# A change to a kernel

A Trainium2 kernel in Tile. Each change is traced through the code before it is run; then its result is given, and at the end why.

## The inputs

From the reference program:

~~~python
D_MODEL = 1024
BATCH = 1
SEQ = 1024
DEPTH = 2
HEAD_DIM = 64
ATTN_HEADS = 8
ATTN_KV_HEADS = 2
ATTN_GROUP = ATTN_HEADS // ATTN_KV_HEADS
WINDOW = 128
ATTN_BLOCK = 128
ROPE_THETA = 10000.0
RET_HEADS = 4
RET_DK = 64
RET_DV = 64
RET_CHUNK = 128
GLA_HEADS = 4
GLA_DK = 32
GLA_DV = 64
GLA_CHUNK = 64
GLA_GATE_RANK = 16
GLA_GATE_NORMALIZER = 16.0
EPS = 1e-6
ATTN_W = ATTN_HEADS * HEAD_DIM
RET_W = RET_HEADS * RET_DV
GLA_W = GLA_HEADS * GLA_DV
D_MIX = ATTN_W + RET_W + GLA_W
IN_SIZES = (
    ATTN_HEADS * HEAD_DIM, ATTN_KV_HEADS * HEAD_DIM, ATTN_KV_HEADS * HEAD_DIM, ATTN_W,
    RET_HEADS * RET_DK, RET_HEADS * RET_DK, RET_HEADS * RET_DV, RET_W,
    GLA_HEADS * GLA_DK, GLA_HEADS * GLA_DK, GLA_HEADS * GLA_DV, GLA_W,
    GLA_GATE_RANK,
)
D_IN = sum(IN_SIZES)
IN_SPLITS = [int(s) for s in np.cumsum(IN_SIZES)[:-1]]
kernel_name = "hymba_style_swa_retention_gla_hybrid"
_drawn_inputs = setup_inputs
def setup_inputs(seed: int = 0) -> dict:
    key = jax.random.key(seed)
    ks = jax.random.split(key, 16)
    f32 = jnp.float32
    x = jax.random.normal(ks[0], (BATCH, SEQ, D_MODEL), f32)
    c = jax.random.normal(ks[1], (BATCH, D_MODEL), f32)
    positions = jnp.broadcast_to(jnp.arange(SEQ, dtype=jnp.int32)[None, :], (BATCH, SEQ))
    w_mod = jax.random.normal(ks[2], (DEPTH, D_MODEL, 3 * D_MODEL), f32) * (0.5 * D_MODEL ** -0.5)
    b_mod = jax.random.normal(ks[3], (DEPTH, 3 * D_MODEL), f32) * 0.01
    pre_norm_gain = 1.0 + 0.02 * jax.random.normal(ks[4], (DEPTH, D_MODEL), f32)
    post_norm_gain = 1.0 + 0.02 * jax.random.normal(ks[5], (DEPTH, D_MODEL), f32)
    w_in = jax.random.normal(ks[6], (DEPTH, D_MODEL, D_IN), f32) * (D_MODEL ** -0.5)
    attn_sinks = 0.5 * jax.random.normal(ks[7], (DEPTH, ATTN_HEADS), f32)
    gla_gate_w = jax.random.normal(ks[8], (DEPTH, GLA_GATE_RANK, GLA_HEADS * GLA_DK), f32) * (GLA_GATE_RANK ** -0.5)
    gla_gate_b = 0.01 * jax.random.normal(ks[9], (DEPTH, GLA_HEADS * GLA_DK), f32)
    gla_norm_gain = 1.0 + 0.02 * jax.random.normal(ks[10], (DEPTH, GLA_DV), f32)
    w_out = jax.random.normal(ks[11], (DEPTH, D_MIX, D_MODEL), f32) * (D_MIX ** -0.5)
    return {"x": x, "c": c, "positions": positions, "w_mod": w_mod, "b_mod": b_mod,
            "pre_norm_gain": pre_norm_gain, "post_norm_gain": post_norm_gain, "w_in": w_in,
            "attn_sinks": attn_sinks, "gla_gate_w": gla_gate_w, "gla_gate_b": gla_gate_b,
            "gla_norm_gain": gla_norm_gain, "w_out": w_out}
def setup_inputs(seed=0):
    import zlib
    import numpy as np
    out = dict(_drawn_inputs(seed))
    spreads = {}
    factors = {'b_mod': 2.88,
     'pre_norm_gain': 3.588,
     'post_norm_gain': 6.445,
     'attn_sinks': 22.73,
     'gla_gate_b': 8.0,
     'gla_norm_gain': 8.0}
    for name, (base, spread) in spreads.items():
        noise = np.random.default_rng([zlib.crc32(name.encode()), seed]).standard_normal(out[name].shape)
        drawn = base * np.exp(spread * noise) if base else spread * noise
        out[name] = __import__('jax').numpy.asarray(drawn.astype(out[name].dtype))
    for name, factor in factors.items():
        out[name] = (out[name] * factor).astype(out[name].dtype)
    return out
~~~

## The kernel

This version passes the check below. Parts that the changes do not touch are left out, as marked.

~~~python
import math
from contextlib import ExitStack
import numpy as np
import concourse.bass as bass
import concourse.tile as tile
from concourse import bass_utils, mybir
from concourse._compat import with_exitstack
F32 = mybir.dt.float32
F32R = mybir.dt.float32r
I32 = mybir.dt.int32
AF = mybir.ActivationFunctionType
ALU = mybir.AluOpType
AX = mybir.AxisListType
P = 128
D = 1024
S = 1024
DEPTH = 2
NT = S // P
NP_ = NT // 2
KT = D // P
EPS = 1e-6
# ... lines 22 to 39 left out
PLACES = {0: (0, 0, 272), 1: (0, WIDE, 256), 2: (0, WIDE + SLOT, 272)}
PLACES.update({3 + i: (1, i * SLOT, 256) for i in range(4)})
PLAIN = 2
SW = dict(W00=6, T1=3, W11=4, W10=5, T2=2, T3=0, T4=1)
# ... lines 44 to 46 left out
    PLACE.append(dict(gg=_w, rg=5, rq=6, rk=_w, rv=5, gqk=6, gv=_w, kv=5, aq0=6, aq1=_w, ag0=5, ag1=_w,
                      o0=_t[0], o1=_t[1], o2=5, o3=6))
LOG_CLAMP = -24.0
def host_constants():
# ... lines 51 to 56 left out
    freq = np.concatenate([rope, ret]).astype(f)
# ... lines 58 to 78 left out
def trunk(ctx: ExitStack, tc: tile.TileContext, ins, cst, out):
    nc = tc.nc
    V, A, G, T = nc.vector, nc.scalar, nc.gpsimd, nc.tensor
    x_in, c_in, pos_in, w_mod, b_mod, pre_g, post_g, w_in, sinks, gw_in, gb_in, gn_in, w_out, w_ga, w_last, w_m0 = [
        ins[n] for n in _INS
    ]
    cp = ctx.enter_context(tc.tile_pool(name="const", bufs=1))
    bp = ctx.enter_context(tc.tile_pool(name="big", bufs=1))
    gp = ctx.enter_context(tc.tile_pool(name="work", bufs=2))
    ps = ctx.enter_context(tc.tile_pool(name="psum", bufs=3, space=bass.MemoryType.PSUM))
    dr = ctx.enter_context(tc.tile_pool(name="dram", bufs=1, space=bass.MemoryType.DRAM))
    uid = [0]
    def nm(s):
        uid[0] += 1
        return f"{s}_{uid[0]}"
    def mod_stage():
        return gp.tile([P, 512], F32, tag="sm8", name=nm("ms"), bufs=BMOD)
    def t2(dt=F32):
        return gp.tile([P, 512], dt, tag="t2", name=nm("t2"), bufs=B2)
    def t1(dt=F32):
        return gp.tile([P, 256], dt, tag="t1", name=nm("t1"), bufs=B1)
    def stage():
        return gp.tile([P, 512], F32, tag="st", name=nm("st"), bufs=BST)
    def small(w, dt=F32):
        return gp.tile([P, w], dt, tag="sm", name=nm("sm"), bufs=BS)
    def scores(name):
        t = gp.tile([P, 528], F32, tag="smx", name=nm(name), bufs=SMB)
        return t[:, 0:516].rearrange("p (h q) -> p h q", h=4)
    def mm():
        return ps.tile([P, 512], F32, tag="mm", name=nm("mm"), bufs=MMB)
    def aux(dt=F32):
        return ps.tile([P, 512], dt, tag="aux", name=nm("aux"), bufs=8 - MMB)
    def f(ap):
        return ap.bitcast(F32)
    arenas = [bp.tile([P, 2 * WIDE + SLOT], F32R, name="arena0")]
    def place(i):
        n, o, w = PLACES[i]
        return arenas[n][:, o:o + 2 * KT * w].rearrange("p (a k n) -> p a k n", a=2, k=KT)
    def both(x, y):
        return bass.AP(x.tensor, x.offset, [x.ap[0], (y.offset - x.offset, 2), (1, 256)])
    def eng(k):
        return G if EN[k] == "G" else V
    def copy(k, dst, src):
        if EN[k] == "A":
            A.activation(dst, src, AF.Copy)
# ... lines 124 to 132 left out
    def mult(dst, lhsT, rhs, start, stop, cost=None):
# ... lines 134 to 146 left out
    def transp(dst, src, idn):
        T.transpose(dst, src, idn)
        clk[0] += 0.056 if src.dtype == F32R else 0.109
    def lat(key, l):
        return L[key + "@1"] if l and key + "@1" in L else L[key]
    def job(gen):
        jobs.append([clk[0], None, gen])
    def flag(name, lat=0.0):
        flags[name] = clk[0] + lat
# ... lines 156 to 180 left out
    def await_flag(name):
        while name not in flags or flags[name] > clk[0]:
            pump()
            if name in flags and flags[name] <= clk[0]:
                break
            rs = [r for r in map(ready, jobs) if r is not None]
            if name in flags:
                rs.append(flags[name])
            assert rs, name
            clk[0] = max(clk[0], min(rs))
    def cload(name, dt=F32, eng=nc.sync):
        a = cst[name]
        t = cp.tile(list(a.shape), dt, name="c_" + name)
        eng.dma_start(t, a)
        return t
# ... lines 196 to 206 stand in the diff
    V.memset(mhalf, -0.5)
    xs = dr.tile([NT, P, D], F32, name="xs")
    mixS = dr.tile([NT, P, 2, KT, P], F32, name="mixS")
    mixF = dr.tile([NT, P, KT, P], F32, name="mixF")
    aoS = dr.tile([NT, P, 4, P], F32, name="aoS")
    sgS = dr.tile([NT, P, 256], F32, name="sgS")
    srS = dr.tile([NT, P, 256], F32, name="srS")
    tabS = dr.tile([2, 2, 32, S], F32, name="tabS")
    tabA = dr.tile([4, 32, 2, S], F32, name="tabA")
    tab = cp.tile([P, 2, S], F32, name="tab")
    modc = {}
    modg = {}
    def mod_rows(l, j, eng=nc.sync):
        rows = t1()[0:16, 0:P]
        eng.dma_start(rows[0:8, :], b_mod[l:l + 1, j * D:(j + 1) * D].rearrange("o (k p) -> (o k) p", p=P))
        eng.dma_start(rows[8:16, :], pre_g[l:l + 1, :].rearrange("o (k p) -> (o k) p", p=P))
        return rows
    def mod_rows_t(rows, pool=aux):
        pr = pool()
        transp(pr[:, 0:16], rows, ident[0:16, 0:16])
        rc = small(16)
        V.tensor_copy(rc, pr[:, 0:16])
        return rc
    def mod_cols(l, j, hh, pm, rc):
        res = modc[(l, j)]
        ks = slice(4 * hh, 4 * hh + 4)
        if j == 0:
            V.tensor_tensor(res[:, ks], pm[:, 0:4], rc[:, ks], ALU.add)
        else:
            col = small(4)
            V.tensor_tensor(col, pm[:, 0:4], rc[:, ks], ALU.add)
            V.scalar_tensor_tensor(res[:, ks], col, 1.0, rc[:, 8 + 4 * hh:12 + 4 * hh], ALU.add, ALU.mult)
    def mod_tile(l, j):
        modc[(l, j)] = cp.tile([P, KT], F32, name=nm(f"mod{j}"), tag=f"mod{j}")
    def mod_third(l, j):
        if j < 2:
            mod_tile(l, j)
            rows = mod_rows(l, j)
            yield lat("mod1", l)
            rc = mod_rows_t(rows)
        else:
            res = cp.tile([P, D], F32, name=nm("modg"), tag="modg")
            modg[l] = res
        for hh in range(2):
            c0 = j * D + 512 * hh
            acc = gp.tile([P, 512], F32, tag="acc", name=nm("acc"), bufs=1)
            if j == 2:
                G.memset(acc, 0.0)
                nc.sync.dma_start(acc[0:1, :], b_mod[l:l + 1, c0:c0 + 512])
            for k in range(KT):
# ... lines 257 to 262 left out
                yield lat("mod2", l)
            yield lat("mod3", l)
            pm = aux()
            if j < 2:
                for b in range(4):
                    mult(pm[:, b:b + 1], acc[:, b * P:(b + 1) * P], ones[:, 0:1], True, True)
                mod_cols(l, j, hh, pm, rc)
                if j == 0:
                    flag(("modh", l, hh), lat("mod4", l))
            else:
                mult(pm, allones, acc, True, True)
                gain = mod_stage()
                nc.sync.dma_start(gain, post_g[l:l + 1, 512 * hh:512 * hh + 512].to_broadcast((P, 512)))
                V.tensor_tensor(res[:, 512 * hh:512 * hh + 512], pm, gain, ALU.mult)
            yield lat("mod5", l)
        flag(("mod", l, j), lat("mod6", l))
    def mod_all(l, js, after=None):
        if after is not None:
            yield (0.0, after)
        for j in js:
            yield from mod_third(l, j)
    sincos = cp.tile([P, NT, 2, 64], F32, name="sincos")
    TWO_PI = 2.0 * math.pi
    def cw_consts(scale):
        rest = TWO_PI
        cs = []
        for _ in range(4):
            e = math.floor(math.log2(abs(rest))) if rest else 0
            q = 2.0 ** (e - 10)
            v = math.floor(rest / q) * q
            cs.append(v)
            rest -= v
# ... lines 295 to 301 stand in the diff
        V.tensor_tensor(ang.rearrange("p (t k) -> p t k", t=NT), posf.unsqueeze(2).to_broadcast((P, NT, 64)),
                        freq.unsqueeze(1).to_broadcast((P, NT, 64)), ALU.mult)
        yield
        V.tensor_scalar(nn, ang, 1.0 / (TWO_PI * 4096.0), MAGIC, ALU.mult, ALU.add)
        yield
        V.tensor_scalar(nn, nn, MAGIC, None, ALU.subtract)
        yield
        for cv in cw_consts(4096.0):
            V.scalar_tensor_tensor(ang, nn, -cv, ang, ALU.mult, ALU.add)
            yield
        V.tensor_scalar(n2, ang, 1.0 / TWO_PI, MAGIC, ALU.mult, ALU.add)
        yield
        V.tensor_scalar(n2, n2, MAGIC, None, ALU.subtract)
        yield
        for i, cv in enumerate(cw_consts(1.0)):
            V.scalar_tensor_tensor(red, n2, -cv, red if i else ang, ALU.mult, ALU.add)
            yield
        V.tensor_scalar(red, red, PIF, -PIF, ALU.min, ALU.max)
        yield
        rv = red.rearrange("p (t k) -> p t k", t=NT)
        sn, cs = sincos[:, :, 0, :], sincos[:, :, 1, :]
        A.activation(cs, rv, AF.Sin, scale=0.5)
        A.activation(sn, rv, AF.Sin)
        yield
        V.scalar_tensor_tensor(cs, cs, -2.0, cs, ALU.mult, ALU.mult)
        yield
        V.tensor_scalar(cs, cs, 1.0, None, ALU.add)
    def tables_T():
        tbs = []
        for i in range(2):
            yield L["tt1"] if i == 0 else L["tt2"]
            pt = aux()
            for t in range(4):
                transp(pt[:, t * P:(t + 1) * P], sincos[:, 4 * i + t].rearrange("p s k -> p (s k)"), ident)
            tb = t2()
            A.activation(tb, pt, AF.Copy, scale=0.125)
            ts = slice(512 * i, 512 * i + 512)
            nc.sync.dma_start(tabS[:, :, :, ts].rearrange("s c k n -> (s c k) n"), tb)
            tbs.append(tb)
        yield L["tt3"]
        for b in range(4):
            nc.sync.dma_start(tab[32 * b:32 * b + 32], tabS[:, 1].rearrange("s k n -> k s n"))
        flag("tab", L["tt6"])
        for i in range(2):
            for h in range(4):
                yield L["tt4"]
                for j in range(2):
                    nc.sync.dma_start(tabA[h, :, j, 512 * i:512 * i + 512], tbs[i][64 * j:64 * j + 32])
    gnc = cp.tile([P, DEPTH], F32, name="gnc")
# ... lines 351 to 353 left out
    def convert():
        conv, st = flying.pop(0)
        conv(*st)
    def loader(l):
        while queue or flying:
            if queue:
                n, issue, conv = queue.pop(0)
                while flying and sum(len(s) for _, s in flying) + n > LAG + 1:
                    convert()
                flying.append((conv, issue()))
                yield lat("ld1", l)
            else:
                convert()
                yield lat("ld2", l)
        loading[0] = False
    loading = [False]
    def drain():
        while queue:
            n, issue, conv = queue.pop(0)
            while flying and sum(len(s) for _, s in flying) + n > LAG + 1:
                convert()
            flying.append((conv, issue()))
        while flying:
            convert()
    def request(l, n, issue, conv):
        queue.append((n, issue, conv))
        if not loading[0]:
            loading[0] = True
            job(loader(l))
# ... lines 383 to 385 left out
    class Paced:
        def __init__(self, issue, conv):
            self.parts, self.todo, self.out = (issue, conv), list(range(4)), []
        def issue(self):
            kc = self.todo.pop(0)
            self.out.append((kc, self.parts[0](kc)))
        def convert(self):
            kc, st = self.out.pop(0)
            self.parts[1](kc, *st)
    def load(l, name, first=None):
        if l >= DEPTH:
# ... lines 397 to 399 left out
        def issue(kc):
            st = stage().rearrange("p (k n) -> p k n", k=2)
            dma("lw", st, sv[:, 2 * kc:2 * kc + 2, :])
            return (st,)
        def conv(kc, st):
            wt = unit(l, name)
            hi, lo = (wt[:, a, 2 * kc:2 * kc + 2, 0:256] for a in range(2))
            if name[0] == "o" and kc == 3:
                A.activation(hi, st, AF.Copy, scale=gnc[:, l:l + 1])
                V.scalar_tensor_tensor(lo, st, gnc[:, l:l + 1], f(hi), ALU.mult, ALU.subtract)
            else:
                if first:
                    A.activation(hi, st, AF.Copy)
                else:
                    copy(f"whi{kc}", hi, st)
                e = G if first == "AG" or name[0] == "o" and kc == 2 else eng(f"wlo{kc}")
                e.tensor_tensor(lo, st, f(hi), ALU.subtract)
            if kc == 3:
                if name == "gg" and not first:
                    gt = wt[:, :, :, 256:272]
                    st = t1()
# ... lines 421 to 429 left out
    def sw(name):
        n, o, _ = PLACES[SW[name]]
# ... lines 432 to 436 left out
    def sw_split(name, k, st, key):
        w = sw(name)
        copy("sh" + key, w[:, 0, k], st)
        eng("sl" + key).tensor_tensor(w[:, 1, k], st, f(w[:, 0, k]), ALU.subtract)
    def sw_diff(dst, i, k, x, y):
        if i and k > 1:
            V.scalar_tensor_tensor(dst, x, gnc[:, DEPTH - 1:DEPTH], y, ALU.mult, ALU.subtract)
        else:
            eng("sd").tensor_tensor(dst, x, y, ALU.subtract)
    def sw_first(name):
        def conv(k, x, y=None):
            if y is not None:
                sw_diff(x, 0, k, x, y)
            if name[0] == "W" and name[1] == "1" and k > 1:
                w, g = sw(name), gnc[:, DEPTH - 1:DEPTH]
                A.activation(w[:, 0, k], x, AF.Copy, scale=g)
                V.scalar_tensor_tensor(w[:, 1, k], x, g, f(w[:, 0, k]), ALU.mult, ALU.subtract)
            else:
                sw_split(name, k, x, f"w{k}")
            if k == 3:
                flag(("sw", name))
        for k in range(4):
            if name == "T1":
                request(DEPTH - 1, 2, lambda k=k: (sw_load(k, 0, 1), sw_load(k, 0, 0)), lambda *s, k=k: conv(k, *s))
            else:
                i, j = int(name[1]), int(name[2])
                request(DEPTH - 1, 1, lambda k=k: (sw_load(k, i, j),), lambda *s, k=k: conv(k, *s))
    def sw_second():
        drain()
        for k in range(4):
# ... lines 467 to 469 left out
            eng("sd").tensor_tensor(s2, s3, s2, ALU.add)
            sw_split("T2", k, s2, "t2")
# ... lines 472 to 474 left out
            yield L["sw1"]
        for name in ("T2", "T3", "T4"):
            flag(("sw", name))
    PASSES = ((0, 0), (1, 0), (0, 1))
    def accum(dst, lhs_of, rhs_of, ks=range(KT)):
        q = 0
        for a, b in PASSES:
            for k in ks:
                mult(dst, lhs_of(a, k), rhs_of(b, k), q == 0 and ks[0] == 0, q == 3 * len(ks) - 1 and ks[-1] == KT - 1)
# ... lines 484 to 486 left out
    def project(dst, l, t, w, n=256, ks=range(KT)):
        if ks[-1] == KT - 1:
            await_flag(("hT", l, t))
        c = slice((t % 2) * P, (t % 2) * P + P)
        h = hT[(l, t // 2)]
        accum(dst, lambda a, k: h[:, a, k, c], lambda b, k: w[:, b, k, 0:n], ks)
    def project_T(pm, l, hf, w, c):
        h0, h1 = hT[(l, 2 * hf)], hT[(l, 2 * hf + 1)]
        accum(pm.rearrange("p (s n) -> p s n", s=2), lambda a, k: w[:, a, k, c:c + P],
              lambda b, k: both(h0[:, b, k, :], h1[:, b, k, :]))
    def project_P(pm, l, p, w, c):
        h = hT[(l, p)]
        accum(pm, lambda a, k: w[:, a, k, c:c + P], lambda b, k: h[:, b, k, 0:256])
    def rstd_of(ss, w, scale, eps):
        r = small(w)
        if isinstance(eps, float):
            V.tensor_scalar(r, ss, scale, eps, ALU.mult, ALU.add)
        else:
            V.scalar_tensor_tensor(r, ss, scale, eps, ALU.mult, ALU.add)
        G.tensor_tensor(r, r, mhalf[:, :w], ALU.pow)
        return r
    def rstd2(ss):
        sst = small(1)
        V.tensor_tensor(sst, ss[:, 0:1], ss[:, 1:2], ALU.add)
        return rstd_of(sst, 1, 1.0 / D, EPS)
    hT = {}
    def squares(xt, to):
        ss = small(2)
        for j in range(2):
            A.activation(to[j], xt[j], AF.Square, accum_out=ss[:, j:j + 1])
        return ss
    def pre(l, t, xt, xn=None):
        p, tt = divmod(t, 2)
        if tt == 0:
            hT[(l, p)] = place(TOK[l][p])
        h = hT[(l, p)]
        junk = [t2(), t2()]
        r = rstd2(squares(xt, junk))
        xn = xn or junk
        for j in range(2):
            if EN[f"xn{j}"] == "A":
                A.activation(xn[j], xt[j], AF.Copy, scale=r)
            else:
                V.tensor_scalar(xn[j], xt[j], r, None, ALU.mult)
        yield lat("pre1", l)
        for j in range(2):
            yield (0.0, ("modh", l, j))
            x = aux()
            at = [x[:, i * P:(i + 1) * P] for i in range(4)]
            for k in range(4):
                transp(at[k], xn[j][:, k * P:(k + 1) * P], ident)
            hf = t2()
            for k in range(4):
                kt = 4 * j + k
                ks = slice(k * P, (k + 1) * P)
                gain, shift = modc[(l, 1)][:, kt:kt + 1], modc[(l, 0)][:, kt:kt + 1]
                if EN[f"mod{j}"] == "A":
                    A.activation(hf[:, ks], at[k], AF.Identity, scale=gain, bias=shift)
                else:
                    V.tensor_scalar(hf[:, ks], at[k], gain, shift, ALU.mult, ALU.add)
            hv = hf.rearrange("p (k n) -> p k n", k=4)
            hi = h[:, 0, 4 * j:4 * j + 4, tt * P:(tt + 1) * P]
            lo = h[:, 1, 4 * j:4 * j + 4, tt * P:(tt + 1) * P]
            A.activation(hi, hv, AF.Copy)
            eng(f"hlo{j}").tensor_tensor(lo, hv, f(hi), ALU.subtract)
        flag(("hT", l, t), 3.0)
    def pre_first(t, xt):
        yield L["pf3"] + L["pf2"] * (t - 4)
        yield from pre(0, t, xt, xt)
    def mix_tile(dt=F32R):
        return gp.tile([P, 2, KT, P], dt, tag="mx", name=nm("mx"), bufs=2)
# ... lines 558 to 570 stand in the diff
        for t in range(4):
# ... lines 572 to 585 stand in the diff
        posr = gp.tile([8, P], F32, tag="t1", name="posr", bufs=B1)
        V.tensor_copy(posr, pos_i)
        pposf = aux()
        transp(pposf[:, 0:8], posr, ident[0:8, 0:8])
        V.tensor_copy(posf, pposf[:, 0:8])
        more(1)
        A.activation(th0, c_nat, AF.Tanh, scale=0.5)
# ... lines 593 to 612 stand in the diff
            hT[(0, p)] = place(TOK[0][p])
        def products(b, ts):
            for t in ts:
                h = hT[(0, t // 2)]
# ... lines 617 to 675 stand in the diff
    causal = cload("causal")
    mask2 = cload("mask2", I32)
    curmask = cload("curmask", I32)
    rmask = cload("rmask")
    hmask = cload("hmask")
# ... lines 681 to 689 stand in the diff
        gat.append(gp.tile([P, NT * P], F32R, tag="kT1", name=nm("gaT"), bufs=1)[:, 0:512])
        G.memset(f(gat[-1]), 1.0)
    stR = cp.tile([P, 2, P], F32, name="stR")
    stG = cp.tile([P, 4, 64], F32, name="stG")
    stC = cp.tile([P, 64], F32, name="stC")
    gz = {}
    def gla_tiles():
        for b in range(2):
            z_ = mix_tile(F32).rearrange("p a k q -> p (a k q)")
            G.memset(z_, 0.0)
            if b == 0:
                gz["kx"] = z_[:, 0:1024].rearrange("p (s c q) -> p s c q", s=4, c=2)
                gz["kd"] = z_[:, 1024:1792].rearrange("p (s q) -> p s q", s=3)
            else:
# ... lines 704 to 714 stand in the diff
    for l in range(DEPTH):
        c = slice(P * l, P * l + P)
        for r in (0, 16, 32):
            nc.sync.dma_start(gwf[r:r + 16, c], gw_in[l])
        nc.sync.dma_start(gwf[48:50, c], gb_in[l:l + 1, :].to_broadcast((2, P)))
    gwv = gwf.rearrange("p (l n) -> p l n", l=2)
    G.tensor_copy(gwt, gwv)
    G.tensor_tensor(gwt[32:49], gwv[32:49], f(gwt[32:49]), ALU.subtract)
    def rotary(dst, src, nh, t, kind):
        s4 = src.rearrange("p (h c k) -> p h c k", h=nh, c=2)
        sn = sincos[:, t, 0, kind * 32:kind * 32 + 32]
        cs = sincos[:, t, 1, kind * 32:kind * 32 + 32]
        b = gp.tile([P, 256], F32, tag="tr", name=nm("tr"), bufs=1)
        b4 = b[:, 0:nh * 64].rearrange("p (h c k) -> p h c k", h=nh, c=2)
        d4 = dst.rearrange("p (h c k) -> p h c k", h=nh, c=2)
        V.tensor_tensor(d4, s4, cs.unsqueeze(1).unsqueeze(1).to_broadcast((P, nh, 2, 32)), ALU.mult)
        snb = sn.unsqueeze(1).to_broadcast((P, nh, 32))
        V.tensor_tensor(b4[:, :, 0, :], s4[:, :, 1, :], snb, ALU.mult)
        V.tensor_tensor(b4[:, :, 1, :], s4[:, :, 0, :], snb, ALU.mult)
        V.tensor_tensor(d4[:, :, 0, :], d4[:, :, 0, :], b4[:, :, 0, :], ALU.subtract)
        V.tensor_tensor(d4[:, :, 1, :], d4[:, :, 1, :], b4[:, :, 1, :], ALU.add)
    def new_kv():
        kv.clear()
        kv["kT"] = [gp.tile([P, NT * P], F32R, tag=f"kT{a}", name=nm("kT"), bufs=1) for a in range(2)]
        kv["v"] = {}
    def split(hi, lo, src):
        A.activation(hi, src, AF.Copy)
        V.tensor_tensor(lo, src, f(hi), ALU.subtract)
    def split_later(mq, q, name):
        yield lat("aq6", name[1])
        for j in range(2):
            split(mq[:, 0, j], mq[:, 1, j], q[j])
        flag(name, lat("aq2", name[1]))
    def attn_kv(l, t, pk):
        kr = t1()[:, 0:P]
        v = kv["v"]
        v[t] = gp.tile([P, P], F32, tag="va", name=nm("va"), bufs=VDB)
        A.activation(v[t], pk[:, 128:256], AF.Copy)
        rotary(kr, pk[:, 0:128], 2, t, 0)
        yield lat("kv1", l)
        pt = aux()
        transp(pt[:, 0:P], kr, ident)
        split(kv["kT"][0][:, t * P:(t + 1) * P], kv["kT"][1][:, t * P:(t + 1) * P], pt[:, 0:P])
        flag(("kT", l, t), lat("kv2", l))
    def attn_rot(l, hf, g, w_):
        sn, cs = t2(), t2()
        for s, d in ((0, sn), (1, cs)):
            nc.sync.dma_start(d, tabA[:, :, s, 512 * hf:512 * hf + 512].rearrange("h k n -> (h k) n"))
        u, w = [t2(), t2()], [t2(), t2()]
        for c in range(2):
            pm = mm()
            project_T(pm, l, hf, w_, c * P)
# ... lines 767 to 769 left out
        V.tensor_tensor(u[0], u[0], w[0], ALU.subtract)
        V.tensor_tensor(u[1], u[1], w[1], ALU.add)
        q = w
        for j in range(2):
            A.activation(q[j], u[j], AF.Copy)
# ... lines 775 to 778 left out
        kv[(hf, g)] = mq
        job(split_later(mq, q, ("q", l, hf, g)))
    def attn_run(l):
        for hf in range(2):
            for g in range(2):
                for t in range(4 * hf, 4 * hf + 4):
                    yield (lat("aq7" if hf else "aq1", l), ("q", l, hf, g))
                    yield (0.0, ("kT", l, t))
                    job(attn_q(l, t, g, kv[(hf, g)]))
    def attn_q(l, t, g, q):
        sm = scores("smx")
        V.tensor_copy(sm[:, :, 128], sink8[:, l, 4 * g:4 * g + 4])
        if t == 0:
            G.memset(sm[:, :, 0:128], -1e30)
        else:
            vd = gp.tile([P, P], F32, tag="vd", name=nm("vd"), bufs=3)
            G.tensor_tensor(vd, kv["v"][t], kv["v"][t - 1], ALU.subtract)
        pss = [aux(), aux()]
# ... lines 797 to 805 left out
        if t % 4 == 3:
            flag(("s", l, t // 4, g))
        for r in range(2):
# ... lines 809 to 812 left out
            V.copy_predicated(sv, curmask.unsqueeze(1).to_broadcast((P, 2, P)), pv[:, :, n // P - 1, :])
        mx = small(4)
        V.tensor_reduce(mx, sm, AX.X, ALU.max, negate=True)
        sums = small(4)
        for h in range(4):
            A.activation(sm[:, h, :], sm[:, h, :], AF.Exp, bias=mx[:, h:h + 1],
                         accum_out=sums[:, h:h + 1])
        rs = small(4)
        V.reciprocal(rs, sums)
        eng("pn").tensor_tensor(sm[:, :, 0:128], sm[:, :, 0:128], rs.unsqueeze(2).to_broadcast((P, 4, P)), ALU.mult)
        yield lat("aq3", l)
        pp = aux()
        for h in range(4):
            transp(pp[:, h * P:(h + 1) * P], sm[:, h, 0:128], ident)
        pf = t2()
        copy("pf0", pf, pp)
        parts = [(kv["v"][max(t - 1, 0)], pf)]
        if t > 0:
            pr = t2()
            G.affine_select(h4(pr), h4(pf), [[0, 4], [1, P]], ALU.is_ge, 0.0, base=0, channel_multiplier=-1)
# ... lines 833 to 860 left out
        ss = small(4)
# ... lines 862 to 874 left out
        A.activation(th, pg, AF.Tanh, scale=0.5)
# ... lines 876 to 902 left out
        A.activation(e, e, AF.Exp, scale=-1.0)
        A.activation(e, e, AF.Ln, bias=1.0)
# ... lines 905 to 1023 left out
        pm = mm()
# ... lines 1025 to 1096 left out
        pm = mm()
# ... lines 1098 to 1100 left out
        A.activation(yg, pm, AF.Square, accum_out=ss[:, nh:nh + 1])
# ... lines 1102 to 1127 left out
    def finish(l, t, ss, yg, r=None):
        r = rstd2(ss) if r is None else r
        xt = [t2(), t2()]
# ... lines 1131 to 1162 left out
    class Pair:
# ... lines 1164 to 1195 left out
        def late(self):
# ... lines 1197 to 1213 left out
        def summed(yg, bank, s, ss, nh, c=slice(0, 512)):
# ... lines 1215 to 1318 left out
    def layer(l):
# ... lines 1320 to 1353 left out
        for p in range(NP_):
            last = p == NP_ - 1
# ... lines 1356 to 1394 left out
        def do_gv(p):
            for t in (2 * p, 2 * p + 1):
                pm = mm()
                project(pm[:, 0:256], l, t, used(l, "gv"))
                vs[t] = t1()
                copy("gv", vs[t], pm[:, 0:256])
                if t % 2:
                    job(gla_core(l, p, qks[p], (vs[t - 1], vs[t])))
                pump()
            if p == NP_ - 1:
                load(l, "aq1")
        def do_kv(p):
            if p == 0:
                new_kv()
            for t in (2 * p, 2 * p + 1):
                pk = mm()
                project(pk[:, 0:256], l, t, used(l, "kv"))
                job(attn_kv(l, t, pk))
# ... lines 1413 to 1425 left out
        job(attn_run(l))
        mx = {}
        def rows(d, hf, *i):
            return d[(slice(4 * hf, 4 * hf + 4), slice(None)) + i].rearrange("t p q -> p t q")
        def gate(g, hf, kk, pm):
            k = 2 * g + kk
            th = t2()
            A.activation(th, pm, AF.Tanh, scale=0.5)
            V.scalar_tensor_tensor(th, th, 1.0, pm, ALU.add, ALU.mult)
            for t in range(4 * hf, 4 * hf + 4):
                yield (0.0, ("ao", l, t, g))
            ao = t2()
            dma("lao", ao.rearrange("p (t q) -> p t q", t=4), rows(aoS, hf, k))
            yield lat("ag1", l)
            V.scalar_tensor_tensor(ao, th, 0.5, ao, ALU.mult, ALU.mult)
            mh, ml = t2(F32R), t2(F32R)
# ... lines 1442 to 1444 left out
            if l == DEPTH - 1:
                t0 = max(PLAIN - 4 * hf, 0)
                if t0 < 4:
                    dma("sm0", rows(mixF, hf, k)[:, t0:4], tiles(ao, slice(t0, 4)))
                ts = slice(0, min(t0 + 1, 4)) if t0 else slice(0, 4, 2)
            copy("mg", tiles(mh, ts), tiles(ao, ts))
            eng("mgl").tensor_tensor(tiles(ml, ts), tiles(ao, ts), tiles(f(mh), ts), ALU.subtract)
            for a, m in ((0, mh), (1, ml)):
                dma(f"sm{a}", rows(mixS, hf, a, k)[:, ts], tiles(f(m), ts))
            for t in range(4 * hf, 4 * hf + 4):
                flag(("mix1", l, t, k), lat("lay1", l))
        for hf in range(2):
            for g in range(2):
                attn_rot(l, hf, g, used(l, f"aq{g}"))
                pump()
                if hf:
                    if l == DEPTH - 1 and g == 0:
                        sw_first("W00")
                    else:
                        load(l, ("o3", "ag1")[g])
        for hf in range(2):
            for g in range(2):
                for kk in range(2):
                    pm = mm()
                    project_T(pm, l, hf, used(l, f"ag{g}"), kk * P)
                    job(gate(g, hf, kk, pm))
                    pump()
                if hf and not g:
                    if l == DEPTH - 1:
# ... lines 1474 to 1476 left out
            if not hf:
                if l == DEPTH - 1:
# ... lines 1479 to 1483 left out
        if l == DEPTH - 1:
# ... lines 1485 to 1488 left out
        for t in range(NT - 2):
            mx[t + 1] = load_mix(l, t + 1)
            ss = small(2)
            yg = [t2(), t2()]
            for nh in range(2):
                y_half(l, t, nh, mx[t], ss, yg[nh])
            job(finish(l, t, ss, yg))
            pump()
        hold = {}
        for t in range(NT - 2, NT):
            if t + 1 < NT:
                mx[t + 1] = load_mix(l, t + 1)
            hold[t] = (mx[t], small(2), [t2(), t2()])
            y_half(l, t, 0, hold[t][0], hold[t][1], hold[t][2][0])
        load(l + 1, "gg")
        for t in range(NT - 2, NT):
            r = None
            if t == NT - 1:
                r = y_last(l, hold[t][0], hold[t][1], hold[t][2][1])
            else:
                y_half(l, t, 1, hold[t][0], hold[t][1], hold[t][2][1])
            job(finish(l, t, hold[t][1], hold[t][2], r))
            pump()
        load(l + 1, "rg")
        load(l + 1, "rq")
    new_ga()
# ... lines 1515 to 1521 stand in the diff
    while jobs:
        clk[0] = max(clk[0], min(r for r in map(ready, jobs) if r is not None))
# ... lines 1524 to 1530 stand in the diff
FIXED = ("PE", "Activation", "DVE", "Pool", "SP")
_INS = ["x", "c", "positions", "w_mod", "b_mod", "pre_norm_gain", "post_norm_gain", "w_in", "attn_sinks",
        "gla_gate_w", "gla_gate_b", "gla_norm_gain", "w_out", "w_ga", "w_last", "w_m0"]
def kernel(**inputs):
    import concourse.bacc as _bacc
    nc = _bacc.Bacc("TRN2", target_bir_lowering=False, num_devices=1, dynamic_dma_scratch_size=1024)
    arrays, ins, cst = {}, {}, {}
    heads = np.arange(512).reshape(2, 4, 64).transpose(1, 0, 2).reshape(-1)
    icols, orows = np.arange(D_IN), np.arange(D)
    icols[AG:AG + 512], orows[0:512] = AG + heads, heads
# ... lines 1541 to 1544 left out
    def blocks(a, starts, n):
        return np.stack([a[:, :, c:c + n].reshape(-1, KT, P, n).transpose(0, 2, 1, 3) for c in starts], 1)
    inputs["w_in"] = blocks(w_in, [c for _, c in UNITS[:NIN]], 256)
    inputs["w_ga"] = blocks(w_in, [GA], 16)[:, 0]
    inputs["w_out"] = blocks(w_out, [c for _, c in UNITS[NIN:]], 256)[:DEPTH - 1]
    inputs["w_last"] = w_out[DEPTH - 1].reshape(KT, P, 2, 512).transpose(2, 0, 1, 3)
    inputs["w_m0"] = np.asarray(inputs["w_mod"])[0, :, :2 * D].reshape(P, KT, 2, KT, P).transpose(3, 0, 1, 2, 4)
    inputs["w_mod"] = np.asarray(inputs["w_mod"]).reshape(DEPTH, P, KT, 3, 2, 512).transpose(0, 3, 4, 1, 2, 5)
# ... lines 1553 to 1560 left out
    out = nc.dram_tensor("out_0_dram", (1, S, D), F32, kind="ExternalOutput").ap()
# ... lines 1562 to 1566 left out
~~~

## The check

Each version is built for the chip and then run in the instruction-level simulator with its race detector on. The run must end, and the outputs must be finite and agree with the reference within bounds. A version can fail by a data race, a semaphore race, a deadlock, NaN or inf, wrong values, a read of memory that it has not written, or a refusal by the build. The simulator fills memory that was never written with NaN and refuses most reads of bytes that still belong to an earlier tile. Tile gives a tile its slot at its first write; tiles of one tag take their slots in the order in which the code first writes them, while other ready work may be reordered; a deadlock over slots is found when the kernel is built.

## Change 1, to the kernel above

~~~diff
--- before.py
+++ after.py
@@ -196,11 +196,8 @@
     c_nat = small(8)
     nc.sync.dma_start(c_nat, c_in.rearrange("o (p k) -> p (o k)", p=P))
     ident = cload("ident", eng=A)
-    ones = cload("ones", eng=A)
-    allones = ones[:, 0:1].to_broadcast((P, P))
     pos_i = gp.tile([8, P], I32, tag="t1", name="posi", bufs=B1)
     A.dma_start(pos_i, pos_in.rearrange("o (t p) -> (o t) p", p=P))
-    freq = cload("freq", eng=A)
     c_act = cp.tile([P, 8], F32, name="c_act")
     th0 = small(8)
     mhalf = cp.tile([P, 4], F32, name="mhalf")
@@ -295,7 +292,7 @@
         return [v * scale for v in cs]
     MAGIC = 1.5 * 2.0 ** 23
     posf = small(8)
-    def tables():
+    def tables(freq):
         PIF = float(np.nextafter(np.float32(math.pi), np.float32(0)))
         tmp = mix_tile(F32).rearrange("p a k q -> p (a k q)").rearrange("p (i n) -> p i n", i=4)
         ang, nn, n2, red = (tmp[:, i] for i in range(4))
@@ -558,13 +555,17 @@
     def x_pair():
         xm = mix_tile(F32).rearrange("p a k q -> p (a k q)")
         return [xm[:, 1024 * i:1024 * i + 1024] for i in range(2)]
+    late = []
     def first_stage():
         for j in range(2):
             mod_tile(0, j)
         shift, gain = modc[(0, 0)], modc[(0, 1)]
-        rws = [mod_rows(0, j, A) for j in range(2)]
+        rows = t1()[0:24, 0:P]
+        A.dma_start(rows[0:16, :], b_mod[0:1, 0:2 * D].rearrange("o (k p) -> (o k) p", p=P))
+        A.dma_start(rows[16:24, :], pre_g[0:1, :].rearrange("o (k p) -> (o k) p", p=P))
         w = place(PLACE[0]["gg"])
         low = t1()[:, 0:128].rearrange("p (k n) -> p k n", k=KT)
+        freq = cload("freq", eng=A)
         A.dma_start(low, w_ga[0])
         xk = [gp.tile([P, D], F32, tag=f"kT{t}", name=nm("xk"), bufs=1) for t in range(2)]
         xe = xk + x_pair()
@@ -572,14 +573,15 @@
             nc.sync.dma_start(xe[t], x_in[0, t * P:(t + 1) * P, :])
         wm = bp.tile([P, 4 * SLOT], F32, tag="arena1", name="wm").rearrange("p (b k n) -> p b k n", b=KT, k=KT)
         gg, rg = load(0, "gg", "AG"), load(0, "rg", "AV")
+        gg.issue()
         for b in range(KT):
             for i in range(2):
                 nc.sync.dma_start(wm[:, b, 4 * i:4 * i + 4], w_m0[b, :, 4 * i:4 * i + 4].rearrange("p k j n -> p k (j n)"))
-            if b in (0, 2, 4, 5):
+            if b in (1, 3, 4):
                 gg.issue()
         for _ in range(4):
             rg.issue()
-        sin = tables()
+        sin = tables(freq)
         def more(n):
             for _ in range(n):
                 next(sin, None)
@@ -593,20 +595,23 @@
         V.scalar_tensor_tensor(c_act, th0, 1.0, c_nat, ALU.add, ALU.mult)
         V.tensor_scalar(c_act, c_act, 0.5, None, ALU.mult)
         more(2)
-        rc = [mod_rows_t(r_) for r_ in rws]
+        pr = aux()
+        transp(pr[:, 0:24], rows, ident[0:24, 0:24])
+        rc = small(24)
+        V.tensor_copy(rc, pr[:, 0:24])
         base = small(8)
-        V.tensor_scalar(base, rc[1][:, 0:8], 1.0, None, ALU.add)
+        V.tensor_scalar(base, rc[:, 8:16], 1.0, None, ALU.add)
         sel = small(1)
         V.tensor_reduce(sel, ident[:, 0:97:32], AX.X, ALU.add)
-        more(1)
         for t in range(4):
-            ss = squares([xe[t][:, 512 * j:512 * j + 512] for j in range(2)], [t2(), t2()])
-            r = rstd2(ss)
-            if t == 0:
+            ss = small(1)
+            A.activation(wm[:, KT - 1, 4 * (t % 2):4 * (t % 2) + 4].rearrange("p k n -> p (k n)"), xe[t], AF.Square, accum_out=ss)
+            r = rstd_of(ss, 1, 1.0 / D, EPS)
+            if t == 3:
                 A.activation(w[:, 0, :, 256:272], low, AF.Copy)
                 V.tensor_tensor(w[:, 1, :, 256:272], low, f(w[:, 0, :, 256:272]), ALU.subtract)
-            more(2)
             V.tensor_scalar(xe[t], xe[t], r, None, ALU.mult)
+        gg.convert()
         acc = [aux() for _ in range(4)]
         pm = aux()
         for p in range(2):
@@ -617,59 +622,64 @@
                 c = slice((t % 2) * P, (t % 2) * P + P)
                 for i, (x, y) in enumerate(((0, 0), (0, 1), (1, 0))):
                     mult(acc[t][:, 0:272], h[:, x, b, c], w[:, y, b, 0:272], b == 0 and i == 0, b == KT - 1 and i == 2)
-        for b in range(KT):
-            last = b == KT - 1
-            at = mm()
+        def turn(b):
+            at = [mm(), mm()]
             for t in range(4):
-                transp(at[:, t * P:(t + 1) * P], xe[t][:, b * P:b * P + P], ident)
+                transp(at[t // 2][:, t % 2 * P:t % 2 * P + P], xe[t][:, b * P:b * P + P], ident)
             for k in range(KT):
                 g = k % 4
                 mult(pm[32 * g:32 * g + 32, 0:256], c_act[:, k:k + 1].to_broadcast((P, 32)), wm[:, b, k], k < 4, k > 3, 0.11)
+            return at
+        at = turn(0)
+        for b in range(KT):
             row = t1()
             A.activation(row, pm[:, 0:256], AF.Copy)
-            if b and not last:
-                products(b - 1, (0, 1))
+            if b:
+                products(b - 1, (0,))
             c0 = 256 + 2 * b
             for j in range(2):
                 mult(pm[:, c0 + j:c0 + j + 1], row[:, j * P:(j + 1) * P], sel, True, True)
-            V.scalar_tensor_tensor(gain[:, b:b + 1], pm[:, c0 + 1:c0 + 2], base[:, b:b + 1], rc[1][:, 8 + b:9 + b],
+            V.scalar_tensor_tensor(gain[:, b:b + 1], pm[:, c0 + 1:c0 + 2], base[:, b:b + 1], rc[:, 16 + b:17 + b],
                                    ALU.add, ALU.mult)
-            V.tensor_tensor(shift[:, b:b + 1], pm[:, c0:c0 + 1], rc[0][:, b:b + 1], ALU.add)
-            hf = t2()
-            hv, av = (y.rearrange("p (s n) -> p s n", s=2) for y in (hf, at))
-            hi, lo = (both(hT[(0, 0)][:, a, b, 0:256], hT[(0, 1)][:, a, b, 0:256]) for a in range(2))
-            if last:
-                A.activation(hi, av, AF.Identity, scale=gain[:, b:b + 1], bias=shift[:, b:b + 1])
-                V.tensor_scalar(hf, at, gain[:, b:b + 1], shift[:, b:b + 1], ALU.mult, ALU.add)
-            else:
-                A.activation(hf, at, AF.Identity, scale=gain[:, b:b + 1], bias=shift[:, b:b + 1])
-                A.activation(hi, hv, AF.Copy)
-            V.tensor_tensor(lo, hv, f(hi), ALU.subtract)
+            V.tensor_tensor(shift[:, b:b + 1], pm[:, c0:c0 + 1], rc[:, b:b + 1], ALU.add)
+            for p in range(2):
+                hf = t1()
+                hi, lo = (hT[(0, p)][:, a, b, 0:256] for a in range(2))
+                if p:
+                    V.tensor_scalar(hf, at[p][:, 0:256], gain[:, b:b + 1], shift[:, b:b + 1], ALU.mult, ALU.add)
+                    V.tensor_copy(hi, hf)
+                else:
+                    A.activation(hf, at[p][:, 0:256], AF.Identity, scale=gain[:, b:b + 1], bias=shift[:, b:b + 1])
+                    A.activation(hi, hf, AF.Copy)
+                V.tensor_tensor(lo, hf, f(hi), ALU.subtract)
             if b:
-                products(b - 1, range(4) if last else (2, 3))
-            if b % 2 == 0:
+                products(b - 1, (1, 2, 3))
+            if b < KT - 1:
+                at = turn(b + 1)
+            if b in (0, 2, 4):
                 gg.convert()
-            if b == 0:
-                more(2)
-            elif b == 1:
+            if b < 6:
                 more(1)
-            elif b == 2:
-                more(2)
-                A.activation(th0, c_nat, AF.Tanh, scale=0.5)
         arenas.append(bp.tile([P, 4 * SLOT], F32R, tag="arena1", name="arena1"))
         for _ in range(4):
             rg.convert()
         products(KT - 1, range(4))
+        x6 = gp.tile([P, D], F32, tag="kT0", name=nm("xk"), bufs=1)
+        for t, xt in zip(range(4, NT), x_pair() + [x6]):
+            nc.sync.dma_start(xt, x_in[0, t * P:(t + 1) * P, :])
+            late.append([xt[:, 512 * j:512 * j + 512] for j in range(2)])
+        late.append([t2(), t2()])
+        for j in range(2):
+            nc.sync.dma_start(late[3][j], x_in[0, 7 * P:8 * P, 512 * j:512 * j + 512])
         for j in range(2):
             flag(("modh", 0, j))
-        flag("tables", 2.0)
         for t in range(4):
             flag(("hT", 0, t))
+        late.append(sin)
         return acc
     def late_x():
-        for t, xt in zip(range(4, NT), x_pair() + x_pair()):
-            nc.sync.dma_start(xt, x_in[0, t * P:(t + 1) * P, :])
-            job(pre_first(t, [xt[:, 512 * j:512 * j + 512] for j in range(2)]))
+        for t in range(4, NT):
+            job(pre_first(t, late[t - 4]))
         pump()
     with tc.manual_schedule(engines={getattr(mybir.EngineType, e) for e in FIXED}):
         first = first_stage()
@@ -681,9 +691,6 @@
     reps = cload("reps")
     vdec = cload("vdec")
     cdt = cload("cdt")
-    for r in range(2):
-        nc.sync.dma_start(gnc[64 * r:64 * r + 64], gn_in.rearrange("l k -> k l"))
-    V.tensor_scalar(gnc, gnc, 0.5, None, ALU.mult)
     kv = {}
     gat = []
     def new_ga():
@@ -704,11 +711,24 @@
                 gz["sc"] = [z_[:, 1024 * j:1024 * j + 1024].rearrange("p (c h q) -> p c h q", c=2, h=4)
                             for j in range(2)]
     sink8 = cp.tile([P, 2, 8], F32, name="sink8")
-    sinkn = small(16)
-    nc.sync.dma_start(sinkn, sinks.rearrange("(o a) b -> o (a b)", o=1).to_broadcast((P, 16)))
-    for l in range(DEPTH):
-        V.tensor_copy(sink8[:, l].rearrange("p (m r) -> p m r", r=2),
-                      sinkn[:, 8 * l:8 * l + 8].rearrange("p (r m) -> p m r", r=2))
+    def table_job(sin):
+        yield L["tb1"]
+        for _ in sin:
+            yield L["tb2"]
+        yield from tables_T()
+    ones = cload("ones")
+    allones = ones[:, 0:1].to_broadcast((P, P))
+    def late_consts():
+        yield 10.0
+        sinkn = small(16)
+        nc.sync.dma_start(sinkn, sinks.rearrange("(o a) b -> o (a b)", o=1).to_broadcast((P, 16)))
+        for r in range(2):
+            nc.sync.dma_start(gnc[64 * r:64 * r + 64], gn_in.rearrange("l k -> k l"))
+        yield 8.0
+        V.tensor_scalar(gnc, gnc, 0.5, None, ALU.mult)
+        for l in range(DEPTH):
+            V.tensor_copy(sink8[:, l].rearrange("p (m r) -> p m r", r=2),
+                          sinkn[:, 8 * l:8 * l + 8].rearrange("p (r m) -> p m r", r=2))
     gwt = cp.tile([P, 2, P], F32R, name="gwt")
     gwf = t1()
     G.memset(gwf, 0.0)
@@ -1515,7 +1535,8 @@
     for t in range(4):
         job(gla_logits(0, t, first[t][:, 0:256], first[t][:, 256:272]))
     job(gla_log(0, 0))
-    job(tables_T())
+    job(table_job(late[4]))
+    job(late_consts())
     late_x()
     for l in range(DEPTH):
         layer(l)
@@ -1524,7 +1545,7 @@
         pump()
 B2, B1, BS, BST, MMB, SMB, BMOD = 10, 8, 11, 5, 3, 3, 3
 EN = {"shw0": "V", "shw1": "A", "shw2": "A", "shw3": "A", "slw0": "V", "slw1": "G", "slw2": "V", "slw3": "G", "sht2": "A", "sht3": "A", "sht4": "A", "slt2": "V", "slt3": "G", "slt4": "G", "sd": "V", "mh0": "A", "mh1": "A", "mh2": "A", "mh3": "A", "mf": "A", "ms0": "V", "ms1": "V", "ms2": "V", "ms3": "V", "yg0": "V", "yg1": "V", "ml0": "V", "ml1": "V", "ml2": "V", "ml3": "V", "mod0": "A", "mod1": "V", "qst": "S", "smh": "A", "sml": "S", "sm0": "S", "sm1": "S", "lao": "S", "sao": "S", "lmix": "S", "ssg": "S", "lsg": "S", "ssr": "S", "lsr": "S", "lx": "S", "sx": "A", "lw": "S", "lwm": "S", "whi0": "V", "whi1": "A", "whi2": "A", "whi3": "A", "wlo0": "V", "wlo1": "V", "wlo2": "V", "wlo3": "G", "xn0": "V", "xn1": "V", "hlo0": "V", "hlo1": "V", "rot0": "V", "rot1": "V", "rdec": "V", "kslo": "V", "qslo": "V", "vlo": "G", "kT": "A", "qT": "A", "sprev": "A", "pn": "G", "pf0": "A", "aoc": "A", "hng": "V", "mh": "A", "gso": "V", "mg": "V", "mgl": "V", "rT": "A", "rv": "A", "gv": "A", "gk": "A", "ak0": "V", "ak1": "V", "ak2": "V", "ak3": "V", "kd0": "G", "kd1": "G", "kd2": "G", "kx1": "G", "kx2": "G", "kx3": "V", "kx4": "V", "qb": "G", "stx": "V"}
-L = {"tt6": 3.0, "sw1": 0.45, "ld1": 1.34, "ld2": 1.2, "ld1@1": 1.35, "ld2@1": 1.31, "swW00": 0.0, "swT1": 0.0, "swW11": 0.34, "swW10": 0.4, "tt1": 7.12, "tt2": 1.62, "tt3": 0.84, "tt4": 1.15, "tb1": 12.59, "tb2": 0.89, "rq1": 6.5, "pf3": 11.64, "pf1": 6.18, "pf2": 5.11, "mod1": 4.6, "mod2": 3.86, "mod3": 12.15, "mod4": 6.79, "mod5": 3.18, "mod6": 9.21, "pre1": 7.44, "kv1": 3.56, "kv2": 5.4, "aq1": 6.0, "aq7": 6.12, "ag1": 6.23, "aq2": 2.4, "aq6": 5.2, "aq3": 10.48, "aq4": 7.36, "aq5": 4.92, "hn1": 8.56, "hn2": 2.85, "gz1": 10.94, "gz2": 9.73, "gl1": 2.76, "gd3": 16.72, "gc1": 0.81, "gc2": 1.64, "gc3": 1.94, "gc4": 1.17, "gc6": 1.32, "gc5": 1.06, "rc1": 0.8, "rc2": 2.64, "rc3": 5.87, "rc4": 4.72, "fin1": 6.58, "lay1": 1.0, "gc4@1": 1.09, "mod2@1": 4.0, "mod3@1": 15.1, "mod5@1": 3.36, "mod6@1": 4.11, "pre1@1": 7.83, "kv1@1": 3.37, "kv2@1": 5.28, "aq1@1": 4.66, "aq7@1": 5.28, "ag1@1": 7.05, "aq2@1": 0.82, "aq6@1": 6.35, "aq3@1": 11.11, "aq4@1": 5.23, "aq5@1": 5.22, "hn1@1": 7.81, "hn2@1": 2.85, "gz1@1": 13.93, "gz2@1": 10.64, "gl1@1": 4.6, "gd3@1": 15.9, "gc1@1": 0.31, "gc2@1": 1.94, "gc3@1": 1.33, "gc6@1": 0.86, "gc5@1": 0.94, "rc1@1": 0.0, "rc2@1": 0.87, "rc3@1": 2.72, "rc4@1": 2.98, "fin1@1": 4.28, "lay1@1": 1.54}
+L = {"tt6": 3.0, "sw1": 0.45, "ld1": 1.34, "ld2": 1.2, "ld1@1": 1.35, "ld2@1": 1.31, "swW00": 0.0, "swT1": 0.0, "swW11": 0.34, "swW10": 0.4, "tb1": 6.0, "tb2": 0.9, "tt1": 8.0, "tt2": 1.62, "tt3": 0.84, "tt4": 1.15, "rq1": 6.5, "pf3": 0.3, "pf2": 2.6, "mod1": 4.6, "mod2": 3.86, "mod3": 12.15, "mod4": 6.79, "mod5": 3.18, "mod6": 9.21, "pre1": 7.44, "kv1": 3.56, "kv2": 5.4, "aq1": 6.0, "aq7": 6.12, "ag1": 6.23, "aq2": 2.4, "aq6": 5.2, "aq3": 10.48, "aq4": 7.36, "aq5": 4.92, "hn1": 8.56, "hn2": 2.85, "gz1": 10.94, "gz2": 9.73, "gl1": 2.76, "gd3": 16.72, "gc1": 0.81, "gc2": 1.64, "gc3": 1.94, "gc4": 1.17, "gc6": 1.32, "gc5": 1.06, "rc1": 0.8, "rc2": 2.64, "rc3": 5.87, "rc4": 4.72, "fin1": 6.58, "lay1": 1.0, "gc4@1": 1.09, "mod2@1": 4.0, "mod3@1": 15.1, "mod5@1": 3.36, "mod6@1": 4.11, "pre1@1": 7.83, "kv1@1": 3.37, "kv2@1": 5.28, "aq1@1": 4.66, "aq7@1": 5.28, "ag1@1": 7.05, "aq2@1": 0.82, "aq6@1": 6.35, "aq3@1": 11.11, "aq4@1": 5.23, "aq5@1": 5.22, "hn1@1": 7.81, "hn2@1": 2.85, "gz1@1": 13.93, "gz2@1": 10.64, "gl1@1": 4.6, "gd3@1": 15.9, "gc1@1": 0.31, "gc2@1": 1.94, "gc3@1": 1.33, "gc6@1": 0.86, "gc5@1": 0.94, "rc1@1": 0.0, "rc2@1": 0.87, "rc3@1": 2.72, "rc4@1": 2.98, "fin1@1": 4.28, "lay1@1": 1.54}
 CHUNK = 7
 LAG = 2
 VDB = 8
~~~

### Trace

1. The diff in order:
 - `ones`, `allones` and `freq` loads move: `freq` into `first_stage` on A, `ones` to the default queue after it. `tables` takes `freq`.
 - The two `mod_rows` tiles become one `t1` tile of 24 rows.
 - gg issues move: one up front, then after b = 1, 3, 4. One convert comes before the loop, then b = 0, 2, 4.
 - Row squares write into `wm[:, KT - 1, ...]` instead of `t2` tiles; `ss` is one column.
 - Transposes move into `turn(b)` with two `mm` tiles; `hf` becomes two `t1` tiles per b.
 - x tiles 4 to 7 load in `first_stage`, from one more "mx" tile, "kT0" and two `t2`.
 - The table generator finishes in `table_job`. `gnc` and `sink8` fill in `late_consts`. `L` changes.

2. Rows. `rows[0:16]` receives `b_mod[0:1, 0:2 * D]` cut in 128s, so rows 0 to 7 are shift and 8 to 15 are the scale bias; 16 to 23 are `pre_g`. The transpose gives `pr[:, 0:24]` from [24, 128] with a 24 by 24 identity. Readers use `rc[:, b:b + 1]`, `rc[:, 8:16]` and `rc[:, 16 + b:17 + b]`, which match the old `rc[0][:, b]`, `rc[1][:, 0:8]` and `rc[1][:, 8 + b]`. Columns agree.

3. Stages. gg issues number 1 + 3 = 4 and converts 1 + 3 = 4. Tag "st" has BST = 5, so gg0..3 and rg0 fit. rg1 waits on the sync queue for gg0's convert, rg2 for gg1's, rg3 for gg2's. Could the sync queue hold back something those converts need? All sixteen `wm` loads stand before `rg.issue()`, and the late x loads after it feed no convert. No cycle there.

4. PSUM. MMB = 3 leaves five aux banks: four `acc` and `pm`, once `pposf` and `pr` are released by their copies. `turn(0)` takes mm slots 0 and 1. `turn(1)` takes slot 2, then slot 0, whose reader (`A.activation(hf, at[p]...)` of b = 0) stands earlier in the code. At b = 7 no turn is issued. The 32-partition groups `pm[32 * g:32 * g + 32, 0:256]` start with k < 4 and accumulate at k > 3. The `sel` matmuls go to columns 256 to 271 after `row` has been copied. The next turn starts on columns 0:256 again only after that copy; the sums already taken in 256 upward have been read by V before it in code order.

5. The new junk destination. The view is `wm = bp.tile([P, 4 * SLOT], F32, ...)` as "p (b k n)" with b = k = 8. `w_m0` has shape [8, 128, 8, 2, 128], so n = 256. `wm[:, 7, 0:4]` is 4 x 256 = 1024 elements, the same as `xe[t]`; the shape is legal, and ScalarE may write SBUF. Question: are these bytes free when the squares write them?
 Writers in code order: the loop `for b in range(KT)` issues `nc.sync.dma_start(wm[:, b, 4 * i:4 * i + 4], w_m0[b, ...])` for b = 0 to 7, before `rg.issue()` and `sin = tables(freq)`. The squares come afterwards, in `for t in range(4)`: t = 0 writes `wm[:, 7, 0:4]`, t = 1 `wm[:, 7, 4:8]`, t = 2 the first half again, t = 3 the second half again.

6. Which write stays? Both go through the same tile, and its write-after-write dependency is tracked, so the Square of t = 0 waits for the DMA of b = 7, i = 0. This makes it no race; it makes the overwrite certain. After t = 3, `wm[:, 7, 0:4]` holds x squared of token tile 2 and `wm[:, 7, 4:8]` that of tile 3.

7. Is block 7 loaded again, or never read? The printed lines between the squares and the loop are the normalisation, the split of `low` at t = 3, `gg.convert()`, `acc`, `pm`, the `hT` places, `products`, `turn` and `at = turn(0)`. None reloads `wm`. `turn(0)` reads `wm[:, 0, k]`, `turn(3)` reads `wm[:, 3, k]`; both are intact. At b = 6 the line `at = turn(b + 1)` runs `turn(7)`, whose matmuls read `wm[:, 7, k]` for k = 0 to 7. Every one of those reads takes squares instead of modulation weights.

8. Size of the error. For x of unit variance, x squared has mean about 1, where the weights have a spread of 0.5 / 32 = 0.016. The sum runs over 1024 values of silu(c), whose mean is near 0.2, so `shift[:, 7:8]` and the term in `gain[:, 7:8]` come out near 200 instead of well under 1. Gain is then multiplied by `pre_g`, near 3.6. All of features 896 to 1023 of layer 0 are affected: tiles 0 to 3 through `hT`, and tiles 4 to 7 through `modc[(0, 0)]` and `modc[(0, 1)]` in `pre`. Every projection then sums a wrong block far larger than the other seven.

9. Could that become inf? Attention subtracts its maximum through `bias=mx`. The GLA gate runs `A.activation(e, e, AF.Exp, scale=-1.0)`, and the line that forms `e` is left out, as is the use of `LOG_CLAMP`. A raw logit beyond about -88 would overflow, and logits of hundreds are plausible; whether something bounds them cannot be read here. Finite wrong values are what the printed lines establish.

10. Remaining places. "mx": the first x pair, the table scratch, then the second x pair reuses the first's slot after `xe[2]`, `xe[3]` are last read. The caller of `gla_tiles` is left out, so its order against the end of `table_job` cannot be traced. "kT0": `x6` follows `xk[0]`, last read in `turn(7)`, earlier in code. `late` ends as x4..x7 and then `sin`, so `late[4]` is the generator and `late[t - 4]` the right tile.
 The generator has sixteen yields; 1 + 2 + 6 = 9 are taken in the stage and the rest in `table_job`, before `tables_T`. Any waiter on the removed flag "tables" would be in left-out lines. `gnc` is now halved about 18 clock units in, and its first reader is the o3 convert, far into layer 0.

11. Weighing. The overwritten block 7 is met on every schedule, and the dependency tracking fixes its order. The slot order of "mx" and the overflow of Exp remain possible but rest on unseen lines. The forecast is a run that ends with values far off the reference, with inf or NaN as the main alternative.

Verdict before the run: it gives wrong values (chance of passing: 4 in 100).

### Result

The version produced NaN or inf.

~~~text
NonfiniteError: aux_446_2677 has 5 nan elements, 0.030517578125%
~~~

## Trying a fix

Steps 5 to 7 found it: the Square output destroys block 7 of `wm`. Step 9 left overflow open; the 5 NaN elements in `aux_446_2677`, 0.0305% (so 16384 in all), likely come from it. The squares need scratch that nothing reads; "t2" tiles provide that.

~~~diff
--- before.py
+++ after.py
@@ -605,7 +605,6 @@
         V.tensor_reduce(sel, ident[:, 0:97:32], AX.X, ALU.add)
         for t in range(4):
-            ss = small(1)
-            A.activation(wm[:, KT - 1, 4 * (t % 2):4 * (t % 2) + 4].rearrange("p k n -> p (k n)"), xe[t], AF.Square, accum_out=ss)
-            r = rstd_of(ss, 1, 1.0 / D, EPS)
+            ss = squares([xe[t][:, 512 * j:512 * j + 512] for j in range(2)], [t2(), t2()])
+            r = rstd2(ss)
             if t == 3:
                 A.activation(w[:, 0, :, 256:272], low, AF.Copy)
~~~

Block 7 of `wm` then keeps its DMA data until `turn(7)`, so shift and gain for features 896 to 1023 are right. The eight junk tiles fit the ten "t2" slots and have no readers; twelve short-lived "sm" tiles pass through eleven slots, as in the version before the change. The risk is a second fault hidden by the first: the "mx" order around `gla_tiles`, or a table or constant read before its job writes it. The build got through, which speaks against a deadlock. Chance of passing: 85 in 100.

The patched version passed the check.

The run confirms that the printed failure goes away once the squares leave `wm`; it was not run on a chip, and it does not show which instruction made the NaN. The patch cures the fault. It gives up the one-instruction Square over 1024 columns and the one-column `ss`, taking back `squares` and `rstd2`. Loading block 7 of `wm` after the squares would be another place to mend.

## Why change 1 failed

The last write before a read decides the value. This follows from the code; Tile orders two writes of the same bytes of one tile but does not choose which should win. Before the change the squares went to `t2` tiles, so nothing wrote `wm` between its loads and the matmuls of the loop. A chip would be harmed too, since the enforced order loses the same weights.

The trace in hindsight. Steps 5 to 8 reached the real cause; the error is in the outcome, in steps 9 and 11. Step 9 saw that "logits of hundreds are plausible", then settled on "Finite wrong values are what the printed lines establish". The arithmetic was not carried on.

A gain near 760 on 128 unit-spread features, with weights of spread 1/32, gives projections of spread about 760 x 11.3 / 32 = 270. `gla_gate_w` has spread 1/4 over 16 channels, so gate logits keep that spread. `A.activation(e, e, AF.Exp, scale=-1.0)` would overflow fp32 near an argument of 88. Unless `e` is bounded first, overflow was the likelier event, and a non-finite value on the way counts before the outputs are compared. That this Exp is the one that failed is not shown: the line that forms `e` is left out.

The "mx" question of step 10 stands in lines that the patch leaves alone, and the patched version passes.

To carry over. When a change borrows part of a weight buffer as scratch, check that every read of the weights in those bytes either comes before the first scratch write or follows a load that comes after the last scratch write before that read. If one does not, carry the size of the wrong values through to any Exp before choosing between finite and non-finite.
